# Per-product orderings of the three-part split matmuls, in the mixer projections and the seven-product FFN pairs

A Trainium2 kernel in Tile, reviewed for correctness before it was run.

## The reference

~~~python
import jax, jax.numpy as jnp
from jax import lax
import numpy as np
D_MODEL = 1024
BATCH = 1
SEQ = 512
DEPTH = 1
DEC_BATCH = 1
DEC_SEQ = 64
PAST_LEN = 512
CHUNK = 64
D_A = D_MODEL
D_B = D_MODEL
CONV_A_WIDTH = 3
CONV_B_WIDTH = 31
D_FF = 2816
D_IN = 3 * D_A + 2 * D_B + 2 * D_MODEL
EPS = 1e-6
kernel_name = "hybrid_streaming_conv_encoder_step"
def rms_norm(x, g):
    xf = x.astype(jnp.float32)
    y = xf * lax.rsqrt(jnp.mean(xf * xf, axis=-1, keepdims=True) + EPS)
    return (y * g.astype(jnp.float32)).astype(x.dtype)
def layer_norm(x, g, b):
    xf = x.astype(jnp.float32)
    mu = jnp.mean(xf, axis=-1, keepdims=True)
    var = jnp.mean(jnp.square(xf - mu), axis=-1, keepdims=True)
    y = (xf - mu) * lax.rsqrt(var + EPS)
    return (y * g.astype(jnp.float32) + b.astype(jnp.float32)).astype(x.dtype)
def swiglu_ffn(x, w_gate_up, w_down):
    gate, up = jnp.split(x @ w_gate_up, 2, axis=-1)
    return (jax.nn.silu(gate) * up) @ w_down
def causal_depthwise_conv(x, hist, w):
    width = w.shape[0]
    xp = jnp.concatenate([hist.astype(x.dtype), x], axis=1)
    y = lax.conv_general_dilated(
        xp, w[:, None, :].astype(x.dtype), window_strides=(1,), padding="VALID",
        dimension_numbers=("NWC", "WIO", "NWC"), feature_group_count=x.shape[-1])
    new_hist = xp[:, xp.shape[1] - (width - 1):]
    return y, new_hist
def encoder_layer(x, hist_a, hist_b, ffn1_norm, ffn1_w_gate_up, ffn1_w_down, mix_norm, w_in,
                  conv_a_w, conv_b_w, conv_b_bias, conv_b_ln_g, conv_b_ln_b,
                  w_a_out, w_b_out, w_out, ffn2_norm, ffn2_w_gate_up, ffn2_w_down):
    x = x + 0.5 * swiglu_ffn(rms_norm(x, ffn1_norm), ffn1_w_gate_up, ffn1_w_down)
    h = rms_norm(x, mix_norm)
    p = h @ w_in
    cuts = [D_A, 2 * D_A, 3 * D_A, 3 * D_A + 2 * D_B, 3 * D_A + 2 * D_B + D_MODEL]
    a_b, a_c, a_v, b_u, gate_a, gate_b = jnp.split(p, cuts, axis=-1)
    a_conv, new_a = causal_depthwise_conv(a_c * a_v, hist_a, conv_a_w)
    y_a = (a_b * a_conv) @ w_a_out
    glu = b_u[..., :D_B] * jax.nn.sigmoid(b_u[..., D_B:])
    b_conv, new_b = causal_depthwise_conv(glu, hist_b, conv_b_w)
    b_act = jax.nn.silu(layer_norm(b_conv + conv_b_bias, conv_b_ln_g, conv_b_ln_b))
    y_b = b_act @ w_b_out
    merged = jax.nn.sigmoid(gate_a) * y_a + jax.nn.sigmoid(gate_b) * y_b
    x = x + merged @ w_out
    x = x + 0.5 * swiglu_ffn(rms_norm(x, ffn2_norm), ffn2_w_gate_up, ffn2_w_down)
    return x, new_a, new_b
def setup_inputs(seed: int = 0) -> dict:
    key = jax.random.key(seed)
    k = jax.random.split(key, 24)
    f32 = jnp.float32
    def nrm(kk, shape, scale):
        return jax.random.normal(kk, shape, f32) * scale
    def gain(kk, shape):
        return 1.0 + 0.02 * jax.random.normal(kk, shape, f32)
    L = DEPTH
    return {
        "x_prompt": nrm(k[0], (BATCH, SEQ, D_MODEL), 1.0),
        "x_sample": nrm(k[1], (DEC_BATCH, DEC_SEQ, D_MODEL), 1.0),
        "cache_conv_a": nrm(k[2], (L, DEC_BATCH, CONV_A_WIDTH - 1, D_A), 1.0),
        "cache_conv_b": nrm(k[3], (L, DEC_BATCH, CONV_B_WIDTH - 1, D_B), 1.0),
        "ffn1_norm": gain(k[4], (L, D_MODEL)),
        "ffn1_w_gate_up": nrm(k[5], (L, D_MODEL, 2 * D_FF), D_MODEL ** -0.5),
        "ffn1_w_down": nrm(k[6], (L, D_FF, D_MODEL), D_FF ** -0.5),
        "mix_norm": gain(k[7], (L, D_MODEL)),
        "w_in": nrm(k[8], (L, D_MODEL, D_IN), D_MODEL ** -0.5),
        "conv_a_w": nrm(k[9], (L, CONV_A_WIDTH, D_A), CONV_A_WIDTH ** -0.5),
        "conv_b_w": nrm(k[10], (L, CONV_B_WIDTH, D_B), CONV_B_WIDTH ** -0.5),
        "conv_b_bias": nrm(k[11], (L, D_B), 0.02),
        "conv_b_ln_g": gain(k[12], (L, D_B)),
        "conv_b_ln_b": nrm(k[13], (L, D_B), 0.02),
        "w_a_out": nrm(k[14], (L, D_A, D_MODEL), D_A ** -0.5),
        "w_b_out": nrm(k[15], (L, D_B, D_MODEL), D_B ** -0.5),
        "w_out": nrm(k[16], (L, D_MODEL, D_MODEL), D_MODEL ** -0.5),
        "ffn2_norm": gain(k[17], (L, D_MODEL)),
        "ffn2_w_gate_up": nrm(k[18], (L, D_MODEL, 2 * D_FF), D_MODEL ** -0.5),
        "ffn2_w_down": nrm(k[19], (L, D_FF, D_MODEL), D_FF ** -0.5),
        "final_norm": gain(k[20], (D_MODEL,)),
    }
def reference(x_prompt, x_sample, cache_conv_a, cache_conv_b, ffn1_norm, ffn1_w_gate_up,
              ffn1_w_down, mix_norm, w_in, conv_a_w, conv_b_w, conv_b_bias, conv_b_ln_g,
              conv_b_ln_b, w_a_out, w_b_out, w_out, ffn2_norm, ffn2_w_gate_up, ffn2_w_down,
              final_norm):
    xp, xs = x_prompt, x_sample
    pa, pb, sa, sb = [], [], [], []
    for l in range(DEPTH):
        w = (ffn1_norm[l], ffn1_w_gate_up[l], ffn1_w_down[l], mix_norm[l], w_in[l],
             conv_a_w[l], conv_b_w[l], conv_b_bias[l], conv_b_ln_g[l], conv_b_ln_b[l],
             w_a_out[l], w_b_out[l], w_out[l], ffn2_norm[l], ffn2_w_gate_up[l], ffn2_w_down[l])
        zero_a = jnp.zeros((xp.shape[0], CONV_A_WIDTH - 1, D_A), xp.dtype)
        zero_b = jnp.zeros((xp.shape[0], CONV_B_WIDTH - 1, D_B), xp.dtype)
        xp, hpa, hpb = encoder_layer(xp, zero_a, zero_b, *w)
        xs, hsa, hsb = encoder_layer(xs, cache_conv_a[l], cache_conv_b[l], *w)
        pa.append(hpa); pb.append(hpb); sa.append(hsa); sb.append(hsb)
    y_prompt = rms_norm(xp, final_norm)
    y_sample = rms_norm(xs, final_norm)
    new_conv_a_prompt = jnp.stack(pa, axis=0)
    new_conv_b_prompt = jnp.stack(pb, axis=0)
    new_conv_a_sample = jnp.stack(sa, axis=0)
    new_conv_b_sample = jnp.stack(sb, axis=0)
    return (y_prompt, y_sample, new_conv_a_prompt, new_conv_b_prompt, new_conv_a_sample, new_conv_b_sample)
_drawn_inputs = setup_inputs
def setup_inputs(seed=0):
    import zlib
    import numpy as np
    out = dict(_drawn_inputs(seed))
    spreads = {}
    factors = {'ffn1_norm': 4.79,
     'conv_b_bias': 5.01,
     'conv_b_ln_g': 46.387,
     'conv_b_ln_b': 45.075,
     'ffn2_norm': 8.0,
     'final_norm': 8.704,
     'cache_conv_a': 5.662}
    for name, (base, spread) in spreads.items():
        noise = np.random.default_rng([zlib.crc32(name.encode()), seed]).standard_normal(out[name].shape)
        drawn = base * np.exp(spread * noise) if base else spread * noise
        out[name] = __import__('jax').numpy.asarray(drawn.astype(out[name].dtype))
    for name, factor in factors.items():
        out[name] = (out[name] * factor).astype(out[name].dtype)
    return out
~~~

## The kernel before

This version passed the check below.

~~~python
from contextlib import ExitStack
import concourse.bass as bass
import concourse.tile as tile
from concourse import mybir
from concourse._compat import with_exitstack
F32 = mybir.dt.float32
F32R = mybir.dt.float32r
I32 = mybir.dt.int32
AF = mybir.ActivationFunctionType
ALU = mybir.AluOpType
P = 128
D = 1024
KT = D // P
DFF = 2816
FT = DFF // P
SEQ = 512
DSEQ = 64
KU = KT // 2
T = SEQ + DSEQ
H = T // 2
EPS = 1e-6
WA, WB = 3, 31
HA, HB = WA - 1, WB - 1
LA = HA + SEQ + HA + DSEQ
LB = HB + SEQ + HB + DSEQ
R_N1, R_NM, R_N2, R_NF = 0, 1, 2, 3
R_CA = 4
R_CB = R_CA + WA
R_BIAS = R_CB + WB
R_LG, R_LB = R_BIAS + 1, R_BIAS + 2
R_HA = R_LB + 1
R_HB = R_HA + HA
NPAR = R_HB + HB
NHIST = 2 * HB + 2 * HA
GROUPS = (range(0, 5), range(5, 10), range(10, 16), range(16, FT))
LATE = range(3, KT)
HALVES = ((0, H), (H, T))
LATE_SPANS = (((0, 304),), ((304, T),))
FIRST_KS = (1, 3, 4)
WARM = 10
PLAIN = {"f1": 3, "f2": 1}
IN_TURN = (0, 4, 1, 5, 2, 6, 3, 7)
SIX = ((0, 0), (1, 0), (0, 1), (1, 1), (2, 0), (2, 1))
RAWS = 6
NS_COL, NS_LOAD = 1 / 2.4, 32 / 2.4
NS_EL, NS_OP = 1 / 0.96, 70
RAW_J = 3
AHEAD = 1500
class Ordered:
    def __init__(self, tc, engine, cost=None):
        self.tc, self.engine, self.cost, self.time = tc, engine, cost, 0.0
    def __getattr__(self, op):
        fn = getattr(self.engine, op)
        def call(*args, **kwargs):
            if self.cost is not None:
                self.time += self.cost(op, args[0], args[-1])
            return self.tc.keep_in_program_order(fn(*args, **kwargs))
        return call
def columns(ap):
    n = 1
    for size in ap.shape[1:]:
        n *= size
    return n
def dve_cost(op, out, _):
    n = columns(out)
    if op == "tensor_scalar":
        return n * NS_EL / 2 + 2 * NS_OP
    return n * NS_EL + NS_OP * (2 if op == "scalar_tensor_tensor" else 1)
def pe_cost(op, _, moving):
    return columns(moving) * NS_COL + NS_LOAD
@with_exitstack
def tile_encoder_step(
    ctx: ExitStack,
    tc: tile.TileContext,
    x, params, ffn1_gu, ffn1_dn, w_in, w_a_out, w_b_out, w_out, ffn2_gu, ffn2_dn,
    y, hist,
):
    nc = tc.nc
    pe, dve, sca, pool = (
        Ordered(tc, e, c)
        for e, c in (
            (nc.tensor, pe_cost), (nc.vector, dve_cost), (nc.scalar, None), (nc.gpsimd, None)
        )
    )
    cpool = ctx.enter_context(tc.tile_pool(name="cpool", bufs=1))
    wraw = ctx.enter_context(tc.tile_pool(name="wraw", bufs=RAWS))
    wsp = ctx.enter_context(tc.tile_pool(name="wsp", bufs=8))
    act = ctx.enter_context(tc.tile_pool(name="act", bufs=44))
    conv = ctx.enter_context(tc.tile_pool(name="conv", bufs=KT))
    tmp = ctx.enter_context(tc.tile_pool(name="tmp", bufs=6))
    rpool = ctx.enter_context(tc.tile_pool(name="rpool", bufs=1))
    mmps = ctx.enter_context(tc.tile_pool(name="mmps", bufs=4, space=bass.MemoryType.PSUM))
    uid = [0]
    def nm(s):
        uid[0] += 1
        return f"{s}_{uid[0]}"
    def atile(dt=F32, n=T):
        return act.tile([P, T], dt, tag="act", name=nm("act"))[:, :n]
    def gtile(dt=F32, n=LB):
        return conv.tile([P, 640], dt, tag="g", name=nm("g"))[:, :n]
    def utile(dt=F32, n=KU * P):
        return wsp.tile([P, KU * P], dt, tag="u", name=nm("u"))[:, :n]
    def wtile(dt=F32, n=LB - HB):
        return conv.tile([P, LB - HB], dt, tag="w", name=nm("w"), bufs=6)[:, :n]
    def ttile(dt=F32):
        return tmp.tile([P, T], dt, tag="tmp", name=nm("tmp"))
    def psum2():
        return mmps.tile([P, 2, 512], F32, tag="mm", name=nm("mm"))
    spare = []
    def bank():
        if not spare:
            t = psum2()
            spare.extend((t[:, 0, :], t[:, 1, :]))
        return spare.pop(0)
    def halves(ap):
        return ap.rearrange("p (s n) -> p s n", s=2)
    def half(ap, s):
        return ap[:, s * H : (s + 1) * H]
    ones = cpool.tile([P, P], F32, tag="ones", name="ones")
    pool.memset(ones, 1.0)
    ones_r = cpool.tile([P, P], F32R, tag="ones_r", name="ones_r")
    eps = cpool.tile([P, 1], F32, tag="eps", name="eps")
    pool.memset(eps, EPS)
    prm_src = params.rearrange("p (r j) -> p r j", j=KT)
    gains = cpool.tile([P, R_CA, KT], F32, tag="gains", name="gains")
    sca.dma_start(gains, prm_src[:, :R_CA, :])
    prm = cpool.tile([P, NPAR - R_CA, KT], F32, tag="prm", name="prm")
    hst = cpool.tile([P, KT, NHIST], F32, tag="hst", name="hst")
    X = [cpool.tile([P, T], F32, tag=f"x{j}", name=f"x{j}") for j in range(KT)]
    def table(func):
        t = cpool.tile([P, 1], F32, tag="table", name=nm("table"))
        sca.activation(t, eps, func)
    sca.copy(ones_r, ones)
    warm = psum2()
    for _ in range(WARM):
        pe.matmul(warm[:, 0, :P], ones, ones, start=True, stop=True)
    def par(j, r, n=1):
        return gains[:, r : r + n, j] if r < R_CA else prm[:, r - R_CA : r - R_CA + n, j]
    class Stream:
        def __init__(self, ahead):
            self.raws, self.last, self.loaded = [], [], []
            self.units, self.ready, self.ahead = [], {}, ahead
            self.added, self.begun, self.done = 0, 0, 0
            self.sums, self.eager = {}, False
        def raw(self, w, row0, k, col0):
            ap = w[0, row0 : row0 + k * P, col0 : col0 + P].rearrange("(k p) n -> p k n", p=P)
            self.raws.append((ap, k))
            self.last.append({})
            return len(self.raws) - 1
        def unit(self, src, k, home, low, sums=()):
            n = len(self.units)
            for s in (o for _, ops in sums for o in ops):
                if isinstance(s, int):
                    self.last[s]["added"] = n
            if isinstance(src, int):
                self.last[src]["begun" if low == "dma" else "done"] = n
            self.units.append((src, k, home, low, sums))
            return n
        def load(self, r):
            while len(self.loaded) <= r:
                ap, k = self.raws[len(self.loaded)]
                t = wraw.tile([P, KU, P], F32, tag="raw", name=nm("raw"))[:, :k, :]
                nc.sync.dma_start(t, ap)
                self.loaded.append(t)
        def load_ahead(self):
            while self.eager and len(self.loaded) < len(self.raws):
                r = len(self.loaded)
                if r >= RAWS and any(
                    n >= getattr(self, stage) for stage, n in self.last[r - RAWS].items()
                ):
                    break
                self.load(r)
        def source(self, s):
            if not isinstance(s, int):
                return self.sums[s]
            self.load(s)
            return self.loaded[s]
        def add(self):
            _, k, _, _, sums = self.units[self.added]
            for name, ops in sums:
                v = wtile(n=k * P).rearrange("p (k n) -> p k n", n=P)
                a, b = (self.source(o) for o in ops)
                dve.tensor_tensor(v, a, b, op=ALU.add)
                self.sums[name] = v
            self.added += 1
            self.load_ahead()
        def begin(self):
            n = self.begun
            src, k, home, how, _ = self.units[n]
            v = self.source(src)
            make = {"u": utile, "g": gtile, "act": atile}[home]
            hi, lo = (make(F32R, k * P).rearrange("p (k n) -> p k n", n=P) for _ in range(2))
            sca.copy(hi, v)
            if how == "dma":
                sca.mul(lo, hi.bitcast(F32), -1.0)
                pool.dma_start(lo.bitcast(F32), v, accum_op=ALU.add)
            self.ready[n] = (hi, lo)
            self.begun += 1
            self.load_ahead()
        def end(self, low=dve):
            n = self.done
            src, _, _, how, _ = self.units[n]
            if how != "dma":
                hi, lo = self.ready[n]
                low.tensor_tensor(lo, self.source(src), hi.bitcast(F32), op=ALU.subtract)
            self.done += 1
            self.load_ahead()
        def prep(self, low=dve):
            self.add()
            self.begin()
            self.end(low)
        def lead(self, n):
            self.load_ahead()
            n, total = n + self.ahead, len(self.units)
            while self.done < min(total, self.begun, n):
                self.end()
            while self.added < min(total, n + 2):
                self.add()
            while self.begun < min(total, n + 1):
                self.begin()
        def get(self, n):
            self.lead(n)
            while self.done <= n:
                self.end()
            return self.ready.pop(n)
    ws = Stream(6)
    plan = {}
    homes = [0]
    def home(other):
        homes[0] += 1
        return ("u", other)[homes[0] % 2]
    def plan_tile(name, w, row0, ks, col0, other, home_of=None):
        plan[name] = []
        for k in ks:
            r = ws.raw(w, row0, k, col0)
            plan[name].append(ws.unit(r, k, home_of or home(other), "dma"))
            row0 += k * P
    FIRST = [("f1", "g", 0), ("f1", "u", 0), ("f1", "g", 1)]
    def gu_col(part, i):
        return i * P + (DFF if part == "u" else 0)
    def plan_pair(f, gu, i):
        a21, a22, a11, a12 = (
            ws.raw(gu, h * KU * P, KU, gu_col(part, i)) for part in "ug" for h in range(2)
        )
        s1, s2, s3, s4 = (f"{f}{i}s{n}" for n in range(1, 5))
        plan[f, "s", i] = [
            ws.unit(src, KU, home("g"), low, sums)
            for src, low, sums in (
                (a11, "dma", ((s1, (a21, a22)),)),
                (s2, "dve", ((s2, (s1, a11)),)),
                (s1, "dve", ()),
                (s3, "dve", ((s3, (a11, a21)),)),
                (a12, "dma", ()),
                (s4, "dve", ((s4, (s2, a12)),)),
                (a22, "dma", ()),
            )
        ]
    def plan_ffn(f, gu, dn):
        for g, grp in enumerate(GROUPS):
            for i in grp:
                if i >= PLAIN[f]:
                    plan_pair(f, gu, i)
                    continue
                for part in "gu":
                    if (f, part, i) not in plan:
                        plan_tile((f, part, i), gu, 0, (KU, KU), gu_col(part, i), "g")
            n = len(grp)
            for j in range(KT):
                late = f == "f2" and grp[-1] == FT - 1 and j in LATE
                plan_tile(
                    (f, "d", g, j), dn, grp[0] * P, (n - n // 2, n // 2), j * P, "g",
                    "act" if late else None,
                )
    for name in FIRST:
        plan[name] = []
    row = 0
    for k in FIRST_KS:
        for name in FIRST:
            r = ws.raw(ffn1_gu, row, k, gu_col(*name[1:]))
            plan[name].append(ws.unit(r, k, "act", "dve"))
        row += k * P
    plan_ffn("f1", ffn1_gu, ffn1_dn)
    def plan_mixer(name, w, col):
        plan_tile(name, w, 0, (KU, KU), col, "act")
    for j in range(KT):
        for b in (4, 3):
            plan_mixer(("p", b, j), w_in, b * D + j * P)
    for j in range(KT):
        for b in (1, 2, 0):
            plan_mixer(("p", b, j), w_in, b * D + j * P)
    for j in range(KT):
        plan_mixer(("p", 5, j), w_in, 5 * D + j * P)
        plan_mixer(("ya", j), w_a_out, j * P)
    for j in range(KT):
        plan_mixer(("p", 6, j), w_in, 6 * D + j * P)
    for j in range(KT):
        plan_mixer(("yb", j), w_b_out, j * P)
    for j in IN_TURN:
        plan_mixer(("o", j), w_out, j * P)
    plan_ffn("f2", ffn2_gu, ffn2_dn)
    def mm(ps, w, kk, xs, first, last, spans=HALVES):
        (whi, wlo), (xh, xl) = w, xs
        parts = ((whi, xh), (whi, xl), (wlo, xh))
        for n, s in SIX:
            if s < len(spans):
                (a, b), (i, e) = parts[n], spans[s]
                pe.matmul(
                    ps[:, s, : e - i], a[:, kk, :], b[:, i:e],
                    start=first and n == 0, stop=last and n == 2,
                )
    def chunks(name):
        got = []
        for n in plan[name]:
            w = ws.get(n)
            got += [(w, kk) for kk in range(ws.units[n][1])]
        return got
    work = []
    behind = []
    def fill():
        while work and dve.time < pe.time - AHEAD:
            work.pop(0)()
    def take():
        while behind:
            ready, then = behind.pop(0)
            dve.time = max(dve.time, ready)
            then()
    early = {}
    def product(name, xs, then=None, order=None, got=None):
        if name in early:
            return early.pop(name)[:, :, :H]
        ps = psum2()
        if order or got:
            got = got or chunks(name)
            for n, k in enumerate(order or range(len(xs))):
                mm(ps, *got[k], xs[k], n == 0, n == len(xs) - 1)
        else:
            k = 0
            for n in plan[name]:
                w = ws.get(n)
                for kk in range(ws.units[n][1]):
                    mm(ps, w, kk, xs[k], k == 0, k == len(xs) - 1)
                    k += 1
        take()
        if then is None:
            dve.time = max(dve.time, pe.time)
            return ps[:, :, :H]
        fill()
        behind.append((pe.time, lambda: then(ps[:, :, :H])))
    def both(names, xs):
        ps = [psum2() for _ in names]
        ws_ = [chunks(name) for name in names]
        for k in range(len(xs)):
            for p, w in zip(ps, ws_):
                mm(p, *w[k], xs[k], k == 0, k == len(xs) - 1)
        return [p[:, :, :H] for p in ps]
    def high(v):
        hi = atile(F32R)
        sca.copy(hi, v)
        return hi
    def low(v, hi):
        lo = atile(F32R)
        dve.tensor_tensor(lo, v, hi.bitcast(F32), op=ALU.subtract)
        return lo
    def low_by_dma(v, hi):
        lo = atile(F32R)
        sca.mul(lo, hi.bitcast(F32), -1.0)
        pool.dma_start(lo.bitcast(F32), v, accum_op=ALU.add)
        return lo
    def split(v):
        hi = high(v)
        return hi, low(v, hi)
    def split_scaled(v, g):
        hi, lo = atile(F32R), atile(F32R)
        sca.activation(hi, v, AF.Copy, scale=g)
        dve.scalar_tensor_tensor(lo, v, g, hi.bitcast(F32), op0=ALU.mult, op1=ALU.subtract)
        return hi, lo
    class Sum:
        def __init__(self):
            self.acc = rpool.tile([P, T], F32, tag="acc", name=nm("acc"), bufs=2)
            self.n, self.last, self.pending, self.terms = 0, None, [], None
        def square(self, v, by=sca, span=slice(0, T)):
            self.n += 1
            out = (self.acc if self.n == 1 else ttile())[:, span]
            if by is sca:
                by.activation(out, v[:, span], AF.Square)
            else:
                by.tensor_tensor(out, v[:, span], v[:, span], op=ALU.mult)
            if self.n == KT:
                self.last = out
            elif self.n > 1:
                self.pending.append((out, span))
        def add(self, e):
            if self.pending:
                v, span = self.pending.pop(0)
                e.tensor_tensor(self.acc[:, span], self.acc[:, span], v, op=ALU.add)
        def plain(self, v):
            self.n += 1
            if self.n == 1:
                dve.tensor_copy(self.acc, v)
            elif self.n < KT:
                dve.tensor_tensor(self.acc, self.acc, v, op=ALU.add)
            else:
                self.last = v
        def gather(self, span=slice(0, T)):
            acc, hi, lo = (v[:, span] for v in (self.acc, ttile(F32R), ttile(F32R)))
            dve.tensor_tensor(acc, acc, self.last, op=ALU.add)
            sca.copy(hi, acc)
            dve.tensor_tensor(lo, acc, hi.bitcast(F32), op=ALU.subtract)
            self.terms = [(ones_r, hi), (ones_r, lo)]
        def total(self, spans=HALVES):
            p = psum2()
            span = slice(spans[0][0], spans[-1][1])
            terms = self.terms or [(ones, self.acc[:, span]), (ones, self.last)]
            for s, (i, e) in enumerate(spans):
                for n, (one, v) in enumerate(terms):
                    pe.matmul(
                        p[:, s, : e - i], one, v[:, i - span.start : e - span.start],
                        start=n == 0, stop=n == 1,
                    )
            n = spans[0][1] - spans[0][0]
            return p[:, :, :n] if len(spans) == 2 else p[:, 0, :n]
    def rstd(total, spans=HALVES):
        a, t = ttile(), ttile()
        r = rpool.tile([P, T], F32, tag="r", name=nm("r"), bufs=2)
        tot = total.total(spans)
        span = slice(spans[0][0], spans[-1][1])
        shaped = halves if len(spans) == 2 else (lambda v: v)
        a, t, y = a[:, span], t[:, span], r[:, span]
        dve.tensor_scalar(shaped(a), tot, 1.0 / D, EPS, op0=ALU.mult, op1=ALU.add)
        sca.activation(y, a, AF.Abs_reciprocal_sqrt)
        dve.scalar_tensor_tensor(t, y, -0.5, y, op0=ALU.mult, op1=ALU.mult)
        dve.tensor_tensor(t, t, a, op=ALU.mult)
        dve.scalar_tensor_tensor(y, t, 1.5, y, op0=ALU.add, op1=ALU.mult)
        return r
    class Forms:
        def __init__(self, r_g):
            self.r_g, self.b, self.t, self.parts = r_g, {}, {}, {}
        def scale(self, p):
            self.b[p] = [wtile(n=T) for _ in range(2)]
            for b, j in zip(self.b[p], (p, p + KU)):
                sca.activation(b, X[j], AF.Copy, scale=par(j, self.r_g))
        def combine(self, p):
            (b1, b2), (c, d) = self.b.pop(p), (ttile() for _ in range(2))
            for out, a, b, op in (
                (half(c, 0), half(b1, 0), half(b1, 1), ALU.subtract),
                (half(c, 1), half(b2, 1), half(c, 0), ALU.add),
                (half(d, 0), half(b1, 1), half(b2, 1), ALU.subtract),
                (half(d, 1), half(b2, 0), half(c, 1), ALU.subtract),
            ):
                dve.tensor_tensor(out, a, b, op=op)
            self.t[p] = [(v, high(v)) for v in (c, d)]
        def split(self, p, by_dma=False):
            self.parts[p] = [
                (hi, (low_by_dma if by_dma else low)(v, hi)) for v, hi in self.t.pop(p)
            ]
        def operands(self, xg):
            first, second = (
                [(half(hi, s), half(lo, s)) for hi, lo in xg] for s in range(2)
            )
            t1, t2, t3, t4 = (
                [(half(hi, s), half(lo, s)) for hi, lo in (self.parts[p][i] for p in range(KU))]
                for i in range(2) for s in range(2)
            )
            return first[:KU], t2, t1, t3, first[KU:], second[KU:], t4
    ss = Sum()
    xg = []
    def load(j):
        nc.sync.dma_start(X[j], x[j * P : (j + 1) * P, :])
    def begin(j):
        xg.append(split_scaled(X[j], par(j, R_N1)))
    def weights(lo=dve):
        for _ in FIRST:
            ws.prep(lo)
    def squares(*js):
        for j in js:
            ss.square(X[j], pool if j in (0, 2, 4) else sca)
    load(0)
    begin(0)
    squares(0)
    weights()
    load(1)
    begin(1)
    weights()
    load(2)
    load(3)
    begin(2)
    begin(3)
    squares(1, 2)
    weights(pool)
    for j in range(4, KT):
        load(j)
    ss.add(dve)
    ss.add(dve)
    squares(3)
    begin(4)
    begin(5)
    ss.add(dve)
    squares(5, 4)
    ss.add(dve)
    ss.add(dve)
    begin(6)
    begin(7)
    squares(6, 7)
    ss.add(dve)
    ws.eager = True
    for _ in range(4):
        ws.prep()
    forms1 = Forms(R_N1)
    forms1.scale(0)
    forms1.scale(1)
    forms1.combine(0)
    nc.sync.dma_start(prm, prm_src[:, R_CA:, :])
    table(AF.Abs_reciprocal_sqrt)
    first = {name: psum2() for name in FIRST}
    firstw = {}
    for name in FIRST:
        firstw[name] = []
        for n in plan[name]:
            w = ws.ready.pop(n)
            firstw[name] += [(w, kk) for kk in range(ws.units[n][1])]
    for k in range(KT):
        if k == KT - 1:
            R1 = rstd(ss)
        for name in FIRST:
            w, kk = firstw[name][k]
            mm(first[name], w, kk, xg[k], k == 0, k == KT - 1)
    early.update(first)
    name = ("f1", "u", 1)
    ps = product(name, xg)
    early[name] = ps
    def split_early(p):
        one.split(p, by_dma=True)
    def update(j, ps, R=None):
        x = halves(X[j])
        if R is None:
            dve.scalar_tensor_tensor(x, ps, 0.5, x, op0=ALU.mult, op1=ALU.add)
        else:
            t = halves(ttile())
            dve.scalar_tensor_tensor(t, ps, 0.5, halves(R), op0=ALU.mult, op1=ALU.mult)
            dve.tensor_tensor(x, x, t, op=ALU.add)
    def ffn(f, xg, sums, finish, forms, R=None, todo=()):
        todo = list(todo)
        rest = []
        def plain(i, hs):
            nonlocal R
            t, up = ttile(), (f, "u", i)
            ps = product((f, "g", i), xg, order=IN_TURN if f == "f2" and i == 0 else None)
            got = None if up in early else chunks(up)
            if R is None:
                R = rstd(sums)
            ups = product(up, xg, got=got)
            hs.append(None)
            at = len(hs) - 1
            def gate():
                dve.tensor_tensor(halves(t), ps, halves(R), op=ALU.mult)
                sca.activation(t, t, AF.Silu)
            def hidden():
                dve.tensor_tensor(halves(t), ups, halves(t), op=ALU.mult)
                hs[at] = high(t)
            def parts():
                hs[at] = hs[at], low(t, hs[at])
            if f == "f2":
                rest.extend((gate, hidden, parts))
                return
            gate()
            forming()
            hidden()
            parts()
            forming()
            if i < 2:
                for n in plan[f, "gu"[i], 2]:
                    ws.lead(n)
        def forming():
            if todo:
                for step, p in todo.pop(0):
                    step(p)
        def pair(i, hs, last):
            qu, uu, t, cu = (ttile() for _ in range(4))
            q1, u2, u3, u4 = half(qu, 0), half(qu, 1), half(uu, 0), half(uu, 1)
            q = []
            def q7():
                dve.tensor_tensor(u3, q[3], u2, op=ALU.add)
                dve.tensor_tensor(half(cu, 1), u3, q[2], op=ALU.subtract)
            def gate():
                dve.tensor_tensor(half(t, 1), q[5], u4, op=ALU.add)
                dve.tensor_tensor(t, t, R, op=ALU.mult)
                sca.activation(t, t, AF.Silu)
            steps = (
                lambda: sca.copy(q1, q[0]),
                lambda: dve.tensor_tensor(u2, q[1], q1, op=ALU.subtract),
                lambda: dve.tensor_tensor(u4, q[2], u2, op=ALU.subtract),
                q7,
                lambda: dve.tensor_tensor(half(t, 0), q[4], q1, op=ALU.add),
                gate,
            )
            for n, xs in enumerate(bs):
                w = ws.get(plan[f, "s", i][n])
                q.append(bank()[:, :H])
                for k in range(KU):
                    (whi, wlo), (xh, xl) = w, xs[k]
                    for m, (l, r) in enumerate(((whi, xh), (whi, xl), (wlo, xh))):
                        pe.matmul(
                            q[n], l[:, k, :], r, start=k == m == 0, stop=k == KU - 1 and m == 2
                        )
                if n > 0:
                    steps[n - 1]()
                if rest:
                    rest.pop(0)()
            hs.append(None)
            at = len(hs) - 1
            def up():
                if last:
                    dve.tensor_tensor(t, t, R, op=ALU.mult)
                dve.tensor_tensor(half(cu, 0), q[6], u3, op=ALU.add)
            def hidden():
                dve.tensor_tensor(cu, cu, t, op=ALU.mult)
                hs[at] = high(cu)
            def parts():
                hs[at] = hs[at], low(cu, hs[at])
            rest.extend((up, hidden, parts))
        for g, grp in enumerate(GROUPS):
            hs = []
            for i in grp:
                if i < PLAIN[f]:
                    plain(i, hs)
                    continue
                if i == PLAIN[f]:
                    bs = forms.operands(xg)
                pair(i, hs, grp[-1] == FT - 1)
            while rest:
                rest.pop(0)()
            spare.clear()
            if grp[-1] < FT - 1:
                for j, ps in enumerate(both([(f, "d", g, j) for j in range(2)], hs)):
                    update(j, ps, R)
                for j in range(2, KT):
                    update(j, product((f, "d", g, j), hs), R)
            else:
                finish(g, hs)
    def finish1(g, hs):
        table(AF.Abs_reciprocal_sqrt)
        ps = both([("f1", "d", g, j) for j in range(2)], hs)
        for j in range(KT):
            update(j, ps[j] if j < 2 else product(("f1", "d", g, j), hs))
            nxg.append(split_scaled(X[j], par(j, R_NM)))
            nss.square(X[j])
            nss.add(dve)
    nss, nxg = Sum(), []
    one = forms1
    ffn(
        "f1", xg, ss, finish1, one, R1,
        (
            ((split_early, 0), (one.scale, 2), (one.combine, 1)),
            ((split_early, 1), (one.scale, 3), (one.combine, 2)),
            ((one.split, 2), (one.combine, 3)),
            ((one.split, 3),),
        ),
    )
    ss, xg = nss, nxg
    ss.gather()
    def gate(ps, t, dst, h):
        for d0, s, n0, n in ((h, 0, 0, H), (h + H, 1, 0, SEQ - H), (2 * h + SEQ, 1, SEQ - H, DSEQ)):
            dve.tensor_tensor(
                dst[:, d0 : d0 + n], ps[:, s, n0 : n0 + n], t[:, s * H + n0 : s * H + n0 + n],
                op=ALU.mult,
            )
    def history(dst, h, j, r_h):
        pool.memset(dst[:, :h], 0.0)
        pool.tensor_copy(dst[:, h + SEQ : 2 * h + SEQ], par(j, r_h, h))
    def keep_history(src, h, length, j, col):
        pool.tensor_copy(hst[:, j, col : col + h], src[:, SEQ : SEQ + h])
        pool.tensor_copy(hst[:, j, col + h : col + 2 * h], src[:, length - h : length])
    STRETCHES = lambda h: ((0, 0, SEQ), (SEQ, h + SEQ, DSEQ))
    lnsum = Sum()
    C = []
    def taps_of(j, G):
        N = LB - HB
        w = []
        def first():
            w.extend(wtile(n=N) for _ in range(2))
            sca.activation(
                w[0], G[:, :N], AF.Identity, scale=par(j, R_CB), bias=par(j, R_BIAS)
            )
            sca.activation(w[1], G[:, 1 : 1 + N], AF.Copy, scale=par(j, R_CB + 1))
        def tap(k):
            v = w[k % 2]
            dve.scalar_tensor_tensor(
                v, G[:, k : k + N], par(j, R_CB + k), v, op0=ALU.mult, op1=ALU.add
            )
        def total():
            c = G[:, :T]
            for o, i, n in STRETCHES(HB):
                dve.tensor_tensor(
                    c[:, o : o + n], w[0][:, i : i + n], w[1][:, i : i + n], op=ALU.add
                )
            C.append(c)
        work.insert(max(0, len(work) - 6), first)
        work.extend((lambda k=k: tap(k)) for k in range(2, WB))
        work.append(total)
        work.append(lambda: lnsum.plain(C[j]))
    def scaled(js, R):
        ts = [ttile() for _ in js]
        his = []
        for j, t in zip(js, ts):
            dve.scalar_tensor_tensor(t, X[j], par(j, R_NM), R, op0=ALU.mult, op1=ALU.mult)
            his.append(high(t))
        return [(hi, low(t, hi)) for hi, t in zip(his, ts)]
    R = None
    xn = []
    gates = {}
    def gate_b(j, raw):
        def then(ps):
            t = gates[j] = ttile()
            if raw:
                dve.tensor_tensor(halves(t), ps, halves(R), op=ALU.mult)
                sca.activation(t, t, AF.Sigmoid)
                dve.tensor_tensor(t, t, R, op=ALU.mult)
            else:
                sca.activation(halves(t), ps, AF.Sigmoid)
        return then
    def value_b(j):
        G = gtile()
        history(G, HB, j, R_HB)
        def then(ps):
            gate(ps, gates.pop(j), G, HB)
            keep_history(G, HB, LB, j, 0)
            taps_of(j, G)
        return then
    for j in range(KT):
        raw = j < RAW_J
        xs = xg if raw else xn
        product(("p", 4, j), xs, gate_b(j, raw))
        if R is None:
            R = rstd(ss)
        if raw:
            xn.extend(scaled(range(3 * j, min(KT, 3 * j + 3)), R))
        product(("p", 3, j), xs, value_b(j))
    xg = xn
    AB = []
    def c_of(j):
        def then(ps):
            t = gates[j] = ttile()
            sca.copy(halves(t), ps)
        return then
    def cv_of(j):
        G = wtile(n=LA)
        history(G, HA, j, R_HA)
        def then(ps):
            gate(ps, gates.pop(j), G, HA)
            keep_history(G, HA, LA, j, 2 * HB)
            N = LA - HA
            w = gates[j] = wtile(n=N)
            sca.activation(w, G[:, 0:N], AF.Copy, scale=par(j, R_CA))
            for k in range(1, WA):
                dve.scalar_tensor_tensor(
                    w, G[:, k : k + N], par(j, R_CA + k), w, op0=ALU.mult, op1=ALU.add
                )
        return then
    def b_of(j):
        def then(ps):
            w, a = gates.pop(j), ttile()
            for d0, s, n0, n, i in (
                (0, 0, 0, H, 0), (H, 1, 0, SEQ - H, H), (SEQ, 1, SEQ - H, DSEQ, HA + SEQ)
            ):
                dve.tensor_tensor(
                    a[:, d0 : d0 + n], ps[:, s, n0 : n0 + n], w[:, i : i + n], op=ALU.mult
                )
            AB.append(split(a))
        return then
    for j in range(KT):
        for b, of in ((1, c_of), (2, cv_of), (0, b_of)):
            product(("p", b, j), xg, of(j))
    M, SGB, BA = [], [], []
    def center(j, mu):
        dve.tensor_tensor(C[j], C[j], mu, op=ALU.subtract)
        var.square(C[j])
        var.add(dve)
    def swish(i, RL, sig={}):
        if i < KT:
            dve.tensor_tensor(C[i], C[i], RL, op=ALU.mult)
            sig[i] = ttile()
            sca.activation(sig[i], C[i], AF.Sigmoid, scale=par(i, R_LG), bias=par(i, R_LB))
        j = i - 1
        if 0 <= j < KT:
            dve.tensor_scalar(
                C[j], C[j], par(j, R_LG), par(j, R_LB), op0=ALU.mult, op1=ALU.add
            )
            dve.tensor_tensor(sig[j], sig[j], C[j], op=ALU.mult)
            BA.append(high(sig[j]))
        j = i - 2
        if 0 <= j < KT:
            BA[j] = (BA[j], low(sig[j], BA[j]))
    def ga_of(j):
        def then(ps):
            t = gates[j] = ttile()
            sca.activation(halves(t), ps, AF.Sigmoid)
        return then
    def ya_of(j):
        def then(ps):
            m = atile() if j < 4 else wtile(n=T)
            dve.tensor_tensor(halves(m), ps, halves(gates.pop(j)), op=ALU.mult)
            M.append(m)
        return then
    stage, held = [0], [0]
    def advance():
        nonlocal var, mu, RL
        if stage[0] == 0 and len(C) == KT and not work:
            lnsum.gather()
        elif stage[0] == 1:
            mu = ttile()
            sca.mul(halves(mu), lnsum.total(), 1.0 / D)
            var = Sum()
            work.extend((lambda i=i: center(i, mu)) for i in range(KT))
        elif stage[0] == 2 and not work:
            var.gather()
        elif stage[0] == 3 and not held[0]:
            held[0] = 1
            return
        elif stage[0] == 3:
            RL = rstd(var)
        else:
            return
        stage[0] += 1
    var = mu = RL = None
    for j in range(KT):
        if j == 5:
            while len(C) < KT:
                work.pop(0)()
        product(("p", 5, j), xg, ga_of(j))
        advance()
        product(("ya", j), AB, ya_of(j))
        advance()
    take()
    sca.dma_start(hist.rearrange("(j p) n -> p j n", p=P), hst)
    while stage[0] < 4:
        while work:
            work.pop(0)()
        advance()
    work.extend((lambda i=i: swish(i, RL)) for i in range(KT + 2))
    def gb_of(j):
        def then(ps):
            while work and j >= 2 and len(BA) < j - 1:
                work.pop(0)()
            sg = wtile(n=T) if j < 2 else gtile(n=T)
            sca.activation(halves(sg), ps, AF.Sigmoid)
            SGB.append(sg)
        return then
    for j in range(KT):
        product(("p", 6, j), xg, gb_of(j))
    while work:
        work.pop(0)()
    take()
    MS = []
    for j in range(KT):
        ps = product(("yb", j), BA)
        dve.tensor_tensor(halves(SGB[j]), ps, halves(SGB[j]), op=ALU.mult)
        dve.tensor_tensor(M[j], M[j], SGB[j], op=ALU.add)
        MS.append(split(M[j]))
    ss = Sum()
    xg = [None] * KT
    forms = Forms(R_N2)
    table(AF.Abs_reciprocal_sqrt)
    for n, j in enumerate(IN_TURN):
        ps = product(("o", j), MS)
        dve.tensor_tensor(halves(X[j]), ps, halves(X[j]), op=ALU.add)
        xg[j] = split_scaled(X[j], par(j, R_N2))
        ss.square(X[j])
        ss.add(dve)
        p = n // 2
        if n % 2:
            forms.scale(p)
        elif p > 0:
            forms.combine(p - 1)
            if p > 1:
                forms.split(p - 2)
    ss.gather()
    forms.combine(KU - 1)
    forms.split(KU - 2)
    forms.split(KU - 1)
    def finish2(g, hs):
        fsum = Sum()
        table(AF.Abs_reciprocal_sqrt)
        ps = both([("f2", "d", g, j) for j in range(2)], hs)
        for j in range(LATE[0]):
            update(j, ps[j] if j < 2 else product(("f2", "d", g, j), hs))
            fsum.square(X[j])
            fsum.add(dve)
        late = {}
        ydst = y.rearrange("(q a p) t -> q p a t", a=2, p=P)
        ys = {}
        def gained(j, span):
            n = span.stop - span.start
            q, a = j // 2, j % 2
            if a == 0:
                ys[q] = gtile(n=2 * n).rearrange("p (a n) -> p a n", a=2)
            sca.activation(ys[q][:, a, :], X[j][:, span], AF.Copy, scale=par(j, R_NF))
        def put(spans, engine, queues):
            i, e = spans[0]
            RF = rstd(fsum, spans)[:, i:e].unsqueeze(1).broadcast_to((P, 2, e - i))
            for q in range(KT // 2):
                engine.tensor_tensor(ys[q], ys[q], RF, op=ALU.mult)
                queues[q % 2].dma_start(ydst[q, :, :, i:e], ys[q])
        for n, spans in enumerate(LATE_SPANS):
            i, e = spans[0]
            span = slice(i, e)
            fsum.n = LATE[0]
            for j in LATE:
                if n == 0:
                    late[j] = chunks(("f2", "d", g, j))
                ps = psum2()
                for k, (w, kk) in enumerate(late[j]):
                    mm(ps, w, kk, hs[k], k == 0, k == len(hs) - 1, spans)
                xj = X[j][:, span]
                dve.scalar_tensor_tensor(
                    xj, ps[:, 0, : e - i], 0.5, xj, op0=ALU.mult, op1=ALU.add
                )
                if n > 0 and j == LATE[0]:
                    put(LATE_SPANS[0], pool, (nc.sync, nc.sync))
                    fsum.terms = None
                fsum.square(X[j], span=span)
                fsum.add(dve)
                if j == LATE[0]:
                    for b in range(LATE[0]):
                        gained(b, span)
                gained(j, span)
            if n == 0:
                fsum.gather(span)
        put(spans, dve, (nc.sync, sca))
    ffn("f2", xg, ss, finish2, forms)
_WEIGHTS = [
    'ffn1_w_gate_up', 'ffn1_w_down', 'w_in', 'w_a_out', 'w_b_out', 'w_out', 'ffn2_w_gate_up',
    'ffn2_w_down',
]
def kernel(**inputs):
    import numpy as _np
    import concourse.bacc as _bacc
    import concourse.tile as _tile
    from concourse import mybir as _mybir
    from concourse.bass_utils import run_bass_kernel_spmd as _run
    def rows(name):
        return _np.asarray(inputs[name]).reshape(-1, D)
    x = _np.ascontiguousarray(_np.concatenate([rows('x_prompt'), rows('x_sample')]).T)
    params = _np.concatenate([rows(n) for n in (
        'ffn1_norm', 'mix_norm', 'ffn2_norm', 'final_norm', 'conv_a_w', 'conv_b_w', 'conv_b_bias',
        'conv_b_ln_g', 'conv_b_ln_b', 'cache_conv_a', 'cache_conv_b')])
    params = _np.ascontiguousarray(
        params.reshape(NPAR, KT, P).transpose(2, 0, 1)).reshape(P, NPAR * KT)
    nc = _bacc.Bacc("TRN2", target_bir_lowering=False, num_devices=1)
    arrays, args = {}, []
    given = {'x': x, 'params': params}
    given.update((n, _np.ascontiguousarray(inputs[n])) for n in _WEIGHTS)
    for name, a in given.items():
        arrays[f"in_{name}_dram"] = a
        args.append(nc.dram_tensor(f"in_{name}_dram", a.shape, _mybir.dt.from_np(a.dtype), kind="ExternalInput").ap())
    for name, shape in (("y", (D, T)), ("hist", (D, NHIST))):
        args.append(nc.dram_tensor(f"out_{name}_dram", shape, F32, kind="ExternalOutput").ap())
    with _tile.TileContext(nc) as tc:
        tile_encoder_step(tc, *args)
    r = _run(nc, [arrays], core_ids=[0]).results[0]
    y = _np.ascontiguousarray(r["out_y_dram"].T)
    hist = _np.ascontiguousarray(r["out_hist_dram"].T)[None, None]
    b, a = 2 * HB, 2 * HB + HA
    return (
        y[None, :SEQ], y[None, SEQ:],
        hist[:, :, b:a], hist[:, :, :HB], hist[:, :, a:], hist[:, :, HB:b],
    )
~~~

## The change

Each weight-by-activation product is a sum of high·high, high·low and low·high matmuls accumulated in PSUM, and the sum does not depend on the order of its terms. The change lets `mm` take its six-matmul order as a parameter and derives the start and stop flags from that order. It gives some mixer projections an order that walks back over the two column halves. The FFN pairs get one twelve-matmul order per row group, so that successive matmuls can share a stationary or a moving operand in different ways.

~~~diff
--- before.py
+++ after.py
@@ -40,8 +40,20 @@
 WARM = 10
 PLAIN = {"f1": 3, "f2": 1}
 IN_TURN = (0, 4, 1, 5, 2, 6, 3, 7)
 SIX = ((0, 0), (1, 0), (0, 1), (1, 1), (2, 0), (2, 1))
+BACK = ((0, 0), (1, 0), (1, 1), (0, 1), (2, 1), (2, 0))
+PAIRED = ((0, 0), (1, 0), (0, 1), (1, 1), (2, 1), (2, 0))
+BY_TILE = tuple((k, m) for k in range(KU) for m in range(3))
+SAME_INPUT = tuple((k, m) for k in range(KU) for m in (0, 2, 1))
+TO_AND_FRO = tuple((k, m) for k in range(KU) for m in ((1, 0, 2), (2, 0, 1))[k % 2])
+LOW_LAST = tuple((k, m) for ms in ((0, 1), (2,)) for k in range(KU) for m in ms)
+BY_PART = tuple((k, m) for m in range(3) for k in range(KU))
+LOW_FIRST = tuple((k, m) for k in range(KU) for m in (2, 0, 1))
+TWELVE = {
+    "f1": (BY_TILE, SAME_INPUT, TO_AND_FRO, LOW_LAST),
+    "f2": (BY_PART, LOW_FIRST, SAME_INPUT, TO_AND_FRO),
+}
 RAWS = 6
 NS_COL, NS_LOAD = 1 / 2.4, 32 / 2.4
 NS_EL, NS_OP = 1 / 0.96, 70
 RAW_J = 3
@@ -297,17 +309,19 @@
         plan_mixer(("yb", j), w_b_out, j * P)
     for j in IN_TURN:
         plan_mixer(("o", j), w_out, j * P)
     plan_ffn("f2", ffn2_gu, ffn2_dn)
-    def mm(ps, w, kk, xs, first, last, spans=HALVES):
+    def mm(ps, w, kk, xs, first, last, spans=HALVES, six=SIX):
         (whi, wlo), (xh, xl) = w, xs
         parts = ((whi, xh), (whi, xl), (wlo, xh))
-        for n, s in SIX:
+        opens = {s: n for n, s in reversed(six)}
+        closes = {s: n for n, s in six}
+        for n, s in six:
             if s < len(spans):
                 (a, b), (i, e) = parts[n], spans[s]
                 pe.matmul(
                     ps[:, s, : e - i], a[:, kk, :], b[:, i:e],
-                    start=first and n == 0, stop=last and n == 2,
+                    start=first and n == opens[s], stop=last and n == closes[s],
                 )
     def chunks(name):
         got = []
         for n in plan[name]:
@@ -337,9 +351,10 @@
             k = 0
             for n in plan[name]:
                 w = ws.get(n)
                 for kk in range(ws.units[n][1]):
-                    mm(ps, w, kk, xs[k], k == 0, k == len(xs) - 1)
+                    six = {("p", 1): BACK, ("p", 2): BACK, ("p", 0): BACK, ("p", 6): PAIRED}
+                    mm(ps, w, kk, xs[k], k == 0, k == len(xs) - 1, six=six.get(name[:2], SIX))
                     k += 1
         take()
         if then is None:
             dve.time = max(dve.time, pe.time)
@@ -573,9 +588,9 @@
         def forming():
             if todo:
                 for step, p in todo.pop(0):
                     step(p)
-        def pair(i, hs, last):
+        def pair(i, hs, last, twelve):
             qu, uu, t, cu = (ttile() for _ in range(4))
             q1, u2, u3, u4 = half(qu, 0), half(qu, 1), half(uu, 0), half(uu, 1)
             q = []
             def q7():
@@ -595,14 +610,13 @@
             )
             for n, xs in enumerate(bs):
                 w = ws.get(plan[f, "s", i][n])
                 q.append(bank()[:, :H])
-                for k in range(KU):
-                    (whi, wlo), (xh, xl) = w, xs[k]
-                    for m, (l, r) in enumerate(((whi, xh), (whi, xl), (wlo, xh))):
-                        pe.matmul(
-                            q[n], l[:, k, :], r, start=k == m == 0, stop=k == KU - 1 and m == 2
-                        )
+                whi, wlo = w
+                for at, (k, m) in enumerate(twelve):
+                    xh, xl = xs[k]
+                    l, r = ((whi, xh), (whi, xl), (wlo, xh))[m]
+                    pe.matmul(q[n], l[:, k, :], r, start=at == 0, stop=at == len(twelve) - 1)
                 if n > 0:
                     steps[n - 1]()
                 if rest:
                     rest.pop(0)()
@@ -625,9 +639,9 @@
                     plain(i, hs)
                     continue
                 if i == PLAIN[f]:
                     bs = forms.operands(xg)
-                pair(i, hs, grp[-1] == FT - 1)
+                pair(i, hs, grp[-1] == FT - 1, TWELVE[f][g])
             while rest:
                 rest.pop(0)()
             spare.clear()
             if grp[-1] < FT - 1:
~~~

## The check

The check is the build for the chip, then a run in the instruction-level simulator with its race detector on. The run must end, and the outputs must be finite and agree with the reference within bounds. The ways it can end:

A. it passes
B. a data race: two accesses to the same memory (SBUF, PSUM or DRAM) that nothing orders, a PSUM bank conflict among them
C. a semaphore race: a wait that different increments can meet, or an increment or clear that is not ordered with a wait and can change what the wait sees
D. deadlock or hang: instructions wait on each other for ever, whether the build finds the cycle, the simulator stops, or the run times out
E. NaN or inf turns up in an output or on the way
F. wrong values: finite, but they differ from the reference by more than the check allows
G. a read of memory that was never written or still holds another tile's data, or an access out of bounds
H. the build refuses the kernel: no space, an operand or instruction that the hardware rules do not allow, or a check of the builder such as low-precision accumulation
I. the chip stops the program with an error

## The review, before the run

The change permutes PE instructions inside one accumulation group. It adds no tile, DMA or cross-engine step, so the risks are the flags, the completeness of each order, name capture, and what the new order makes the PE wait for.

**Start and stop flags in `mm`.** `opens = {s: n for n, s in reversed(six)}` keeps the earliest `n` per half, because later dictionary writes win in reversed order. `closes` keeps the latest.
- SIX gives opens {0:0, 1:0} and closes {0:2, 1:2}, the old flags.
- BACK gives opens {0:0, 1:1}. Half 1 begins with (1,1), the `whi`·`xl` term, which carries the start, and (0,1) then adds to it. Both halves close on n=2, with (2,1) before (2,0).
- PAIRED gives opens 0 and 0, closes 2 and 2.

`start` still requires `first` and `stop` still requires `last`, so each half has one start and one stop over all k. The PSUM page of the Trainium skill says a starting matmul clears the written-bits of the whole 2 KiB bank in the quadrants it writes. The halves are `ps[:, 0, :]` and `ps[:, 1, :]` of a `[P, 2, 512]` fp32 tile, hence two banks. Half 1's later start cannot clear half 0's bits.

**Single-span callers.** `finish2` passes one span with SIX. Entries with s=1 are skipped, and half 0 opens on 0 and closes on 2.

**Completeness.** BACK and PAIRED each hold all six (n, s) pairs once. With KU=4, BY_TILE, SAME_INPUT, BY_PART and LOW_FIRST hold 4×3=12 distinct pairs. LOW_LAST holds 8+4. TO_AND_FRO takes (1,0,2) for even k and (2,0,1) for odd k, again 12. `start=at == 0` and `stop=at == len(twelve) - 1` match any of them. Both `TWELVE` rows have four entries for the four GROUPS, so `TWELVE[f][g]` stays in range.

**Name capture.** The loop variable `at` in `pair` is also read by the deferred `hidden` and `parts`. It is reassigned by `at = len(hs) - 1` before those closures enter `rest`, and that call never changes it again. Closures popped inside the loop come from an earlier `pair` or `plain` call with its own cell. `l`, `r`, `k` and `m` are not captured.

**Order selection.** All names are tuples, so `name[:2]` is hashable. Only ("p",0), ("p",1), ("p",2) and ("p",6) select a new order. The `order`/`got` path and `both` keep SIX.

**Waits and deadlock.** LOW_FIRST and odd-k TO_AND_FRO read `wlo` sooner, and BY_PART reads all four `xh` before any `xl`. `ws.get(n)` has already issued both weight parts, and `forms.operands` runs after the input splits are issued. No producer sits between the permuted matmuls or depends on one of them. SAME_INPUT finishes with the low weight before the high one, but both are released within the same product, so slot demand at each allocation is unchanged for `u` (8), `g` (8) and `act` (44).

**PSUM reuse.** `bank()` is still called once per product, seven per pair, over four two-bank tiles. The readers in `steps` and `up` are at the same places. The TensorE page states that matmuls complete in program order, so the last write to each bank still bounds the reader's wait.

**Scheduling model.** `pe_cost` sees the same number of columns per product, so `fill` takes the same decisions and the DVE and ACT streams do not change.

**Numerics.** The same terms are summed in fp32 in another order. This moves a result by about an ulp per addition over 12 or 24 accumulations. The dropped low·low term is unchanged.

**Least trusted place.** The half-1 opening in BACK, where the starting term is n=1, would have failed with the old `n == 0` test. The derived flags handle it.

A 95%, B 0.5%, C 0.5%, D 1%, E 0.3%, F 1.5%, G 0.4%, H 0.6%, I 0.2%.

Forecast: A.

## The result

The version passed the check. It also gave the right result on a Trainium2 chip.

## An earlier try

An earlier version of this change read memory that it had not written, or went out of bounds:

~~~text
RuntimeError: Attempt to read data for psum tensor mm_1184_6576 (id: 125) accessed memory that's potentially conflicting with
  - mm_1150_6273 (line 120, id: 121)
~~~

From that version to this one:

~~~diff
--- before.py
+++ after.py
@@ -313,12 +313,14 @@
     def mm(ps, w, kk, xs, first, last, spans=HALVES, six=SIX):
         (whi, wlo), (xh, xl) = w, xs
         parts = ((whi, xh), (whi, xl), (wlo, xh))
+        opens = {s: n for n, s in reversed(six)}
+        closes = {s: n for n, s in six}
         for n, s in six:
             if s < len(spans):
                 (a, b), (i, e) = parts[n], spans[s]
                 pe.matmul(
                     ps[:, s, : e - i], a[:, kk, :], b[:, i:e],
-                    start=first and n == 0, stop=last and n == 2,
+                    start=first and n == opens[s], stop=last and n == closes[s],
                 )
     def chunks(name):
         got = []
~~~

## Which parts matter

Each of these was run through the same check:

- the change without its part at lines 309 to 309 (from `start=first and n == 0, stop=last and n == 2,`) of the kernel before: read memory that it had not written, or went out of bounds ("RuntimeError: Attempt to read data for psum tensor mm_1184_6576 (id: 125) accessed memory that's potentially conflicting with /   - mm_1150_6273 (line 120, id: 121)")

## Why

**The opening flag in `mm`.** This is the one place that the runs decide. `BACK = ((0, 0), (1, 0), (1, 1), (0, 1), (2, 1), (2, 0))` visits half 1 first with part 1, `whi` by `xl`. The earlier try opened a half with `start=first and n == 0`. Under BACK, half 1's first matmul for k=0 then carried no start, so it asked to add onto whatever the bank held.

`psum2` hands out `[P, 2, 512]` fp32 tiles with `bufs=4`. That is four slots of two banks, all eight banks of a partition, and they are used over and over. The bank therefore still belonged to an earlier tile. The simulator stopped with "Attempt to read data for psum tensor mm_1184_6576 (id: 125) accessed memory that's potentially conflicting with" `mm_1150_6273`. The run that put back only the start and stop line gave the same message, so this line is necessary.

Had execution continued, the next half-1 matmul, (0,1), would have carried the start and overwritten. The k=0 high-by-low term of half 1 would have been lost in every `("p", 0)`, `("p", 1)` and `("p", 2)` product. Whether that loss exceeds the bounds was not run.

Now `opens = {s: n for n, s in reversed(six)}` leaves the earliest part of each half, because later dictionary writes win. It gives {0: 0, 1: 1} for BACK and {0: 0, 1: 0} for SIX and PAIRED. Each half gets exactly one start, on its first matmul. `closes` is 2 for both halves in all three orders, so the stop flags equal the old ones.

**The two halves.** `ps[:, 0, :]` and `ps[:, 1, :]` are each 512 fp32 wide, one bank each. By "PSUM — Partial Sum Buffer" in the Trainium skill, a start clears written-bits over the whole 2 KiB bank it lands in, and only that bank. Half 1's start, third in the sequence as under SIX, does not touch half 0.

**The twelve-matmul orders.** `start=at == 0, stop=at == len(twelve) - 1` goes by position. The old test `k == m == 0` would have opened late wherever the order begins elsewhere: TO_AND_FRO begins at (0,1) and LOW_FIRST at (0,2). That covers f1 group 2 and f2 groups 1 and 3. The earlier try already had the positional form, so this slip was not run.

Each order lists twelve distinct (k, m) pairs, so no term is dropped or doubled. `TWELVE[f]` has four entries for four GROUPS.

**The reused name `at`.** The inner loop counts with `at`, and `hidden` and `parts` later read `at` as an index into `hs`. They are safe because `at = len(hs) - 1` follows the loop and precedes `rest.extend((up, hidden, parts))`. Steps popped inside the loop come from earlier calls, which have their own variable. With that assignment above the loop, `hs[at]` would have used 11 in a list of at most six entries. Not run.

**Waits.** `ws.get(n)` issues both weight parts before the first matmul of a unit, and no producer sits between the permuted matmuls. The same tiles are read and released within the same product, so slot demand stays as it was.

**Not settled.** No run isolates PAIRED, any single twelve-order or the derived stop flag, and nothing shows whether any order is faster.

## On a chip

The chip run gave the right result, so correctness is not left open for that run; speed is, since no timing is shown. By the PSUM page already cited, written-bits persist between kernels and a misplaced start raises no error on the chip. That every bank now opens with a start, and so does not depend on leftover bits, rests on the code.

## The review in hindsight

The forecast was right. The deciding step was working out `opens` for each order and noting that for BACK "Half 1 begins with (1,1), the `whi`·`xl` term, which carries the start". The review then named that opening as the least trusted place and said it "would have failed with the old `n == 0` test". The earlier try and the run without that line both failed that way.

One gap is real but small. The review did not say how the old test would fail. With four two-bank slots filling PSUM, the unopened matmul lands on another tile's bytes, so the simulator reports a stale read before any value is compared. The same reasoning applied to the old `k == m == 0` flag would have shown that TO_AND_FRO and LOW_FIRST need the positional form as well; the review only stated that the new flags match any order.

## What to carry to other kernels

When a change reorders matmuls inside an accumulation group, list the first matmul that reaches each PSUM bank and 32-partition quadrant and check that it, and only it, carries the start flag there. A start flag tied to a term's identity instead of its position breaks as soon as some order begins with another term, even if only one of the interleaved banks does so. The simulator shown here reported this as a read of another tile's PSUM data; by the PSUM page the chip raises no error for it.
